# A change to a kernel

A Trainium2 kernel in Tile. Each change is traced through the code before it is run; then its result is given, and at the end why.

## The inputs

From the reference program:

~~~python
D_MODEL = 1024
BATCH = 1
SEQ = 256
DEPTH = 2
GRID_W = 64
CTX_LEN = 256
N_BRANCHES = 3
HG_HEADS = 4
HG_DK = 128
HG_DV = 128
HG_KDIM = HG_HEADS * HG_DK
HG_WIDTH = HG_HEADS * HG_DV
HG_CHUNK = 64
ATT_HEADS = 8
ATT_KV_HEADS = 2
HEAD_DIM = 64
ATT_GROUP = ATT_HEADS // ATT_KV_HEADS
ATT_WIDTH = ATT_HEADS * HEAD_DIM
ATT_KV_WIDTH = ATT_KV_HEADS * HEAD_DIM
ROPE_THETA = 10000.0
ROPE_PAIRS_AXIS = HEAD_DIM // 4
Q_BLOCK = 128
LRU_WIDTH = 512
LRU_BLOCKS = 8
LRU_BLOCK_W = LRU_WIDTH // LRU_BLOCKS
CONV_W = 4
RG_C = 8.0
D_FF = 2816
N_EXPERTS = 8
TOP_K = 2
EPS = 1e-6
IN_SIZES = (HG_KDIM, HG_KDIM, HG_KDIM, HG_WIDTH, HG_WIDTH,
            ATT_WIDTH, ATT_KV_WIDTH, ATT_KV_WIDTH,
            LRU_WIDTH, LRU_WIDTH,
            N_BRANCHES * D_MODEL)
IN_DIM = sum(IN_SIZES)
F32 = jnp.float32
kernel_name = 'hybrid_hgrn2_gqa_rglru_moe_dit'
~~~

The reference program's inputs, by name, type and shape:

~~~text
x: float32 [1, 256, 1024]
c: float32 [1, 1024]
ctx: float32 [1, 256, 1024]
c_ctx: float32 [1024]
ada_w: float32 [2, 1024, 6144]
ada_b: float32 [2, 6144]
mix_norm_w: float32 [2, 1024]
ffn_norm_w: float32 [2, 1024]
w_in: float32 [2, 1024, 7424]
hg_lb_logits: float32 [2, 2, 512]
hg_norm_w: float32 [2, 512]
q_norm_w: float32 [2, 64]
k_norm_w: float32 [2, 64]
lru_conv_w: float32 [2, 4, 512]
lru_conv_b: float32 [2, 512]
lru_wa: float32 [2, 2, 8, 64, 64]
lru_ba: float32 [2, 2, 512]
lru_wx: float32 [2, 2, 8, 64, 64]
lru_bx: float32 [2, 2, 512]
lru_lambda: float32 [2, 2, 512]
w_br_a: float32 [2, 512, 1024]
w_br_b: float32 [2, 512, 1024]
w_br_c: float32 [2, 512, 1024]
w_out: float32 [2, 1024, 1024]
ffn_w_gate: float32 [1, 1024, 2816]
ffn_w_up: float32 [1, 1024, 2816]
ffn_w_down: float32 [1, 2816, 1024]
router_w: float32 [1, 1024, 8]
moe_w_gate: float32 [1, 8, 1024, 2816]
moe_w_up: float32 [1, 8, 1024, 2816]
moe_w_down: float32 [1, 8, 2816, 1024]
final_norm_w: float32 [1024]
~~~

## The kernel

This version passes the check below. Parts that the changes do not touch are left out, as marked.

~~~python
import contextlib
import math
from contextlib import ExitStack
import numpy as np
import concourse.bass as bass
import concourse.tile as tile
from concourse import mybir
from concourse._compat import with_exitstack
F32 = mybir.dt.float32
F32R = mybir.dt.float32r
I32 = mybir.dt.int32
AF = mybir.ActivationFunctionType
ALU = mybir.AluOpType
AX = mybir.AxisListType
PSUM = bass.MemoryType.PSUM
P = 128
KD = 8
NE = 8
FT = 22
EPS = 1e-6
ACT_SETS = {AF.Exp: 6, AF.Ln: 6, AF.Sigmoid: 2, AF.Tanh: 2, AF.Silu: 18}
V_ADAB, V_MIX, V_FFN, V_FIN = 0, 96, 112, 128
V_LB, V_HGW, V_QN, V_KN = 136, 152, 160, 162
V_CW, V_CB, V_BA, V_BX, V_LAM = 164, 196, 204, 220, 236
NVEC = 252
C_ID, C_BD, C_ROT, C_COS, C_SIN = 0, 128, 256, 384, 640
C_IOTA = 896
NCST = 1024
C_I64, C_RNK, C_CAP, C_TRI, C_LT8 = (NCST + o for o in (0, 128, 192, 256, 384))
NCSM = NCST + 448
RANKS = (0, 4, 1, 5, 2, 6, 3, 7)
CAPS = (128, 64, 128, 64, 128, 64, 128, 64)
LEVELS = (0, 1, 2, 4, 8, 16)
def host_constants():
# ... lines 35 to 55 left out
    c[:, C_CAP:C_CAP + 64] = np.tile(np.array(CAPS), 8)[None]
# ... lines 57 to 67 left out
def host_layout(x, c, ctx, c_ctx, ada_w, ada_b, mix_norm_w, ffn_norm_w, w_in, hg_lb_logits, hg_norm_w,
# ... lines 69 to 71 left out
    def tiles(w, kt, cols):
        k, n = w.shape
        return w.reshape(k // (kt * P), kt, P, n // cols, cols).transpose(3, 0, 2, 1, 4).reshape(-1, P, kt * cols)
    def chan(v, n):
        return v.reshape(-1, n, P).transpose(2, 0, 1).reshape(P, -1)
    out = {}
    xs = np.concatenate([ctx[0], x[0]], axis=0)
# ... lines 79 to 87 left out
    qperm = np.concatenate([np.concatenate([heads[j], heads[4 + j]]) for j in range(4)])
    def cols(kind, h):
        if kind == "qg":
            return np.concatenate([128 * h + np.arange(128), 2048 + 128 * h + np.arange(128)])
        if kind == "f":
            return np.concatenate([512 + 128 * h + np.arange(128), 1024 + 128 * h + np.arange(128)])
        if kind == "bq":
            return 2560 + qperm[256 * h:256 * h + 256]
        base = {"v": 1536, "kv": 3072, "cx": 3328, "cg": 3840, "ma": 4352, "mb": 5376, "mc": 6400}[kind]
        return base + 256 * h + np.arange(256)
# ... lines 98 to 104 left out
    moe = np.empty((NE, 33, P, 2048), np.float32)
# ... lines 106 to 140 left out
W_IN_ORDER = [
# ... lines 142 to 145 left out
    [("cx", 0), ("cx", 1), ("v", 0), ("qg", 0), ("v", 1), ("f", 0), ("kv", 0), ("qg", 1), ("cg", 0),
     ("cg", 1), ("bq", 0), ("qg", 2), ("f", 1), ("mc", 0), ("mc", 1), ("mc", 2), ("bq", 1), ("mc", 3),
     ("qg", 3), ("f", 3), ("mb", 0), ("f", 2), ("mb", 1), ("mb", 2), ("mb", 3), ("ma", 0), ("ma", 1),
     ("ma", 2), ("ma", 3)],
]
PLAN = {
    "moe": (4, 1),
    "ps": (3, 3, 1, 1),
    "ffn": (4, 0),
    "mix": ((0, 0), (0, 1)),
    "fa": 11,
    "pre": 4,
    "hold": 5,
    "ff": (1, 1),
    "sg": 1,
    "tt": 2,
    "td": 2,
    "slots": (3, 5, 8),
    "pk": 3,
    "gd": 1,
    "sd": 8,
    "dv": ([], [4, 5, 6, 7, 8, 9, 10, 11, 12, 13, 14, 15, 16, 17, 18]),
    "al": 2,
    "pc": ((), ()),
# ... lines 170 to 173 left out
def tile_kernel(ctx: ExitStack, tc: tile.TileContext, xT, cT, cR, ada_w, w_in, w_br, w_out, ffn_gu, ffn_d, router,
                moe, lru_bd, vec, cst, lmask, outT, dbg=None):
    nc = tc.nc
    V, S, G, T = nc.vector, nc.scalar, nc.gpsimd, nc.tensor
    def dump(name, ap):
        if dbg is not None and name in dbg:
            nc.gpsimd.dma_start(dbg[name], ap)
    const = ctx.enter_context(tc.tile_pool(name="const", bufs=1))
    wpool = ctx.enter_context(tc.tile_pool(name="wpool", bufs=3))
    hpool = ctx.enter_context(tc.tile_pool(name="hpool", bufs=1))
    adp = ctx.enter_context(tc.tile_pool(name="adp", bufs=2))
    xpool = ctx.enter_context(tc.tile_pool(name="xpool", bufs=8))
    tpool = ctx.enter_context(tc.tile_pool(name="tpool", bufs=2))
    psum = ctx.enter_context(tc.tile_pool(name="psum", bufs=1, space=PSUM))
    cnt = [0]
    def nm(s):
        cnt[0] += 1
        return f"{s}_{cnt[0]}"
    def pt(tag, bufs, shape=(P, 512)):
        return psum.tile(list(shape), F32, tag=tag, name=nm(tag), bufs=bufs)
    n_pj, n_pm, n_po, n_pa = PLAN["ps"]
    def pj(shape=(P, 512)):
        return pt("pj", n_pj, shape)
    def pm(shape=(P, 512)):
        return pt("pm", n_pm, shape)
    def pa():
        return pt("pa", n_pa) if n_pa else pm()
    cs_in = const.tile([P, KD, 2], F32, name="cs_in")
    nc.sync.dma_start(cs_in, cT)
    vv = const.tile([P, NVEC], F32, name="vv")
    nc.sync.dma_start(vv, vec)
    xts = []
    for k in range(KD):
        x_t = xpool.tile([P, 512], F32, tag="xm", name=nm("x"))
# ... lines 208 to 210 left out
    cc = const.tile([P, NCST], F32, name="cc")
    lm = const.tile([P, 2, len(LEVELS), 32], I32, name="lm")
    ident = cc[:, C_ID:C_ID + P]
# ... lines 214 to 217 left out
    iota = cc[:, C_IOTA:C_IOTA + P]
    def vcol(off):
        return vv[:, off:off + 1]
    epsc = const.tile([P, 1], F32, name="epsc")
    V.memset(epsc, EPS)
    oned = const.tile([P, P], F32, name="oned")
    V.memset(oned, 1.0 / 1024.0)
    onev = const.tile([P, P], F32, name="onev")
    V.memset(onev, 1.0 / 128.0)
    def sigmoid(out, in_, bias=0.0):
        S.activation(out, in_, AF.Sigmoid, bias=bias)
    csil = const.tile([P, KD, 32], F32, name="csil")
    G.memset(csil, 0.0)
    sg = const.tile([P, KD, 2], F32, name="sg")
    sigmoid(sg, cs_in)
    V.tensor_tensor(csil[:, :, 0:2], sg, cs_in, ALU.mult)
    s8 = const.tile([P, 16], F32, name="s8")
    s8n = const.tile([P, 16], F32, name="s8n")
    lam = vv[:, V_LAM:V_LAM + 16]
    tl = tpool.tile([P, 16], F32, tag="rstd", name="tl")
    S.activation(tl, lam, AF.Abs)
    S.activation(tl, tl, AF.Exp, scale=-1.0)
    lw = tpool.tile([P, 3, 16], F32, tag="tmp", name="lw")
# ... lines 241 to 248 left out
    V.tensor_tensor(tl, tl, lw[:, 0], ALU.mult)
    V.scalar_tensor_tensor(tl, lam, 0.0, tl, ALU.min, ALU.subtract)
    V.tensor_scalar(s8, tl, 8.0, None, ALU.mult)
    V.tensor_scalar(s8n, tl, -8.0, None, ALU.mult)
    s8d = const.tile([P, 16], F32, name="s8d")
    V.tensor_scalar(s8d, tl, 16.0, None, ALU.mult)
    tiny = const.tile([P, 1], F32, name="tiny")
    V.memset(tiny, 1e-37)
    lb = const.tile([P, 4, 8], F32, name="lb")
    l0, l1 = vv[:, V_LB:V_LB + 8], vv[:, V_LB + 8:V_LB + 16]
    V.tensor_tensor(lb[:, 0], l0, l1, ALU.max)
    V.tensor_tensor(lb[:, 1], l0, lb[:, 0], ALU.subtract)
    V.tensor_tensor(lb[:, 2], l1, lb[:, 0], ALU.subtract)
    S.activation(lb[:, 1:3], lb[:, 1:3], AF.Exp)
    V.tensor_tensor(lb[:, 0], lb[:, 1], lb[:, 2], ALU.add)
    V.reciprocal(lb[:, 3], lb[:, 0])
    V.tensor_tensor(lb[:, 1], lb[:, 1], lb[:, 3], ALU.mult)
    V.tensor_tensor(lb[:, 2], lb[:, 2], lb[:, 3], ALU.mult)
    V.tensor_tensor(lb[:, 2], lb[:, 1], lb[:, 2], ALU.add)
    V.tensor_tensor(lb[:, 2], lb[:, 2], lb[:, 1], ALU.subtract)
    V.tensor_scalar(lb[:, 3], lb[:, 2], -1.0, 1.0, ALU.mult, ALU.add)
    lb_v, lb_n = lb[:, 2], lb[:, 3]
    more = {"pool": None, "raw": 0, "sp": 0, "own": []}
    turn = {"raw": 0, "sp": 0}
    def more_buffers(pool, n_raw, n_split):
        more.update(pool=pool, raw=n_raw, sp=n_split)
    def take(kind, base):
        turn[kind] += 1
        own = more["own"] if kind == "raw" else []
        return wpool if turn[kind] % (base + more[kind] + len(own)) < base else more["pool"]
    def load(ap, n=2048):
        if more["own"]:
            j = turn["raw"] % (3 + more["raw"] + len(more["own"]))
            if j in PLAN["slots"]:
                turn["raw"] += 1
                r = more["own"][PLAN["slots"].index(j)]
                nc.sync.dma_start(r[:, :n], ap)
                return r
        p = take("raw", 3)
        r = p.tile([P, 2048], F32, tag="raw", name=nm("raw"), bufs=3 if p is wpool else more["raw"])
        nc.sync.dma_start(r[:, :n], ap)
        return r
    def split(src, shape):
        p = take("sp", 2)
        n = 2 if p is wpool else more["sp"]
        hi = p.tile([P] + list(shape), F32R, tag="whi", name=nm("whi"), bufs=n)
        lo = p.tile([P] + list(shape), F32R, tag="wlo", name=nm("wlo"), bufs=n)
        with tc.high_priority():
            S.activation(hi, src, AF.Copy)
            V.tensor_tensor(lo, src, hi.bitcast(F32), ALU.subtract)
        return hi, lo
    def mm3(ps, w, h, n, first=True, last=True):
        (whi, wlo), (hhi, hlo) = w, h
        for k in range(n):
            T.matmul(ps, whi(k), hhi(k), start=first and k == 0, stop=False)
            T.matmul(ps, whi(k), hlo(k), start=False, stop=False)
            T.matmul(ps, wlo(k), hhi(k), start=False, stop=last and k == n - 1)
    def pair_fn(hi, lo, f):
        return (lambda k: f(hi, k)), (lambda k: f(lo, k))
    mods = [const.tile([P, 48, 2], F32, name=f"mods{i}") for i in range(2)]
    coefs = [[const.tile([P, KD, 2], F32, name=f"coef{i}{n}") for n in range(2)] for i in range(2)]
    def ada(i, n, raw=None):
        if raw is None:
            raw = load(ada_w[i, n])
        raw = raw.rearrange("p (k c) -> p k c", k=KD)
        ps = pm()
        for k in range(KD):
            g = k % 4
            T.matmul(ps[32 * g:32 * g + 32, :256], csil[:, k, :], raw[:, k], start=k < 4, stop=k >= 4,
                     tile_position=(0, 32 * g))
        a = tpool.tile([P, 256], F32, tag="ada", name=nm("ada"), bufs=2)
        V.tensor_copy(a, ps[:, :256])
        return lambda: ada_end(i, n, a)
    def ada_rows(i, n, rows_c, scratch):
        raw = load(ada_w[i, n]).rearrange("p (q k) -> p q k", q=2)
        o = adp.tile([P, 2, 2], F32, tag="o", name=nm("o"))
        for q in range(2):
            for r in range(2):
                V.scalar_tensor_tensor(scratch if r == 0 else raw[:, q], raw[:, q], 1.0, rows_c[:, r], ALU.mult,
                                       ALU.mult, accum_out=o[:, q, r:r + 1])
        ada_bias(i, n, o)
    def ada_end(i, n, a):
        pp = pm((P, 2, P))
        for q in range(2):
            T.transpose(pp[:, q], a[:, q * P:(q + 1) * P], ident)
        o = mods[i][:, 2 * n:2 * n + 2]
        V.tensor_reduce(o, pp.rearrange("p q (g r) -> p q r g", r=32)[:, :, 0:2], AX.X, ALU.add)
        ada_bias(i, n, o)
    def ada_bias(i, n, src):
        o = mods[i][:, 2 * n:2 * n + 2]
        bias = vv[:, V_ADAB + 48 * i + 2 * n:V_ADAB + 48 * i + 2 * n + 2, None]
        V.tensor_tensor(o, src, bias.to_broadcast([P, 2, 2]), ALU.add)
        for w, off, n0 in ((0, V_MIX + 8 * i, 4), (1, V_FFN + 8 * i, 16)):
            if n0 <= n < n0 + 4:
                q = 2 * (n - n0)
                V.scalar_tensor_tensor(coefs[i][w][:, q:q + 2], o, 1.0,
                                       vv[:, off + q:off + q + 2, None].to_broadcast([P, 2, 2]), ALU.add, ALU.mult)
    pending, early, ends, on_rows = [], [], [], []
    def filler(n=1):
        for _ in range(n):
            if pending and pending[0][1] in PLAN["dv"][pending[0][0]]:
                ada_rows(*pending.pop(0), *on_rows)
            elif pending:
                ends.append(ada(*pending.pop(0)))
                if len(ends) > 1:
                    ends.pop(0)()
    def flush():
        while ends:
            ends.pop(0)()
    def rstd_of(ps, n):
        r = tpool.tile([P, 512], F32, tag="rstd", name=nm("rstd"))
        S.activation(r[:, :n], ps[:, :n], AF.Ln, bias=epsc)
        S.activation(r[:, :n], r[:, :n], AF.Exp, scale=-0.5)
        return r
    class Norm:
        def __init__(self, n, direct=None, rows=False):
            self.n, self.k, self.direct, self.rows = n, 0, direct, rows
            if direct:
                return
            self.acc = tpool.tile([P, 512], F32, tag="rstd", name=nm("acc"))[:, :n]
        def add(self, x):
            n = self.n
            if self.direct:
                sq = tpool.tile([P, 512], F32, tag="tmp", name=nm("sq"))[:, :n]
# ... lines 373 to 381 left out
            if self.k:
                sq = tpool.tile([P, 512], F32, tag="tmp", name=nm("sq"))[:, :n]
# ... lines 384 to 399 left out
    def modulate(tiles, norm, a, sh, scratch=None):
        hi = hpool.tile([P, KD, 512], F32R, tag="hhi", name=nm("hhi"))
        lo = hpool.tile([P, KD, 512], F32R, tag="hlo", name=nm("hlo"))
# ... lines 403 to 414 left out
    BOTH = ((0, 0, 256, 1), (256, 256, 256, 0))
    def mixers(i, h, mp, new_merged):
        hhi, hlo = h
# ... lines 418 to 420 left out
        def wk(tag, bufs=1, shape=(P, 512), dt=F32):
            bufs = PLAN["b"][i].get(tag, bufs)
            return mp.tile(list(shape), dt, tag=tag, name=nm(tag), bufs=bufs)
        def project(raw, j, t0):
            w = split(raw.rearrange("p (k c) -> p k c", k=KD)[:, :, j * P:(j + 1) * P], (KD, P))
            ps = pj()
            mm3(ps[:, :512 - t0], pair_fn(*w, lambda t, k: t[:, k]),
                pair_fn(hhi, hlo, lambda t, k: t[:, k, t0:512]), KD)
            return ps
        def put_y(y, j, src):
            hi, lo = wk("yhi", 6, (P, n_o), F32R), wk("ylo", 6, (P, n_o), F32R)
            S.activation(hi, src, AF.Copy)
            V.tensor_tensor(lo, src, hi.bitcast(F32), ALU.subtract)
            y[0][j], y[1][j] = hi, lo
# ... lines 435 to 437 left out
        def silu_of(ps, tag, bufs):
            o = wk(tag, bufs, (P, n_o))
            e = tpool.tile([P, 512], F32, tag="tmp", name=nm("si"))
            with tc.high_priority():
                S.activation(o, ps[:, :n_o], AF.Copy)
            sigmoid(e[:, :n_o], o)
            V.tensor_tensor(o, o, e[:, :n_o], ALU.mult)
            return o
        def natural(ps, tag, bufs):
            vt = tpool.tile([P, 512], F32, tag="tmp", name=nm("vt"))
            with tc.high_priority():
                S.activation(vt, ps, AF.Copy)
            pp = pm((P, 4, P))
            for c in range(4):
                T.transpose(pp[:, c], vt[:, c * P:(c + 1) * P], ident)
            o = wk(tag, bufs, (P, 4, P))
            V.tensor_copy(o, pp)
            return o
# ... lines 456 to 471 left out
        def hgrn_pre(d, hd, fps):
            f, kk = wk("h_f", 3), wk("h_k", 3)
            with tc.high_priority():
                S.activation(f, fps, AF.Sigmoid)
                S.activation(kk, fps, AF.Sigmoid, scale=-1.0)
            if i == 1:
                c = 4 * d + hd
                V.tensor_scalar(f, f, lb_n[:, c:c + 1], lb_v[:, c:c + 1], ALU.mult, ALU.add)
                V.tensor_scalar(kk, kk, lb_n[:, c:c + 1], None, ALU.mult)
            return f, kk
        def hgrn_main(d, hd, f, kk, o):
            q, vn = q_sb[hd], v_nat[hd]
            order = (0, 1, 2, 3) if d == 0 else (1, 0, 3, 2)
# ... lines 485 to 494 left out
            def compact(l, b):
                if pcs[l // nb] is None:
                    pcs[l // nb] = pm((P, nb, n_c, 32))
                ps = pcs[l // nb]
                for c in range(n_c):
                    for j in range(4):
                        t0 = c * P + 32 * j
                        T.matmul(ps[32 * j:32 * j + 32, l % nb, c, :], ko[:, t0:t0 + 32], b[:, t0:t0 + 32],
                                 start=True, stop=True, tile_position=(0, 32 * j))
                V.copy_predicated(sc, lm[:, d, l, None, :].to_broadcast([P, n_c, 32]), ps[:, l % nb])
# ... lines 505 to 554 left out
        def hgrn_finish(hd, o):
            o = o[:, :n_o]
            sq = wk("h_o", 1, (P, n_o))
            S.activation(sq, o, AF.Square)
            ps = pm()
            T.matmul(ps[:, :n_o], onev, sq, start=True, stop=True)
            r = rstd_of(ps, n_o)[:, :n_o]
            V.scalar_tensor_tensor(sq, o, vcol(V_HGW + 4 * i + hd), r, ALU.mult, ALU.mult)
            V.tensor_tensor(sq, sq, g_sb[hd], ALU.mult)
            put_y(ya, hd, sq)
        def lru(j, xps):
# ... lines 566 to 580 left out
            for d in range(2):
# ... lines 582 to 588 left out
                u = xpool.tile([P, 512], F32, tag="xm", name=nm("u")) if i == 0 else wk("l_u", 6)
# ... lines 590 to 613 left out
        def lru_gate(j, gps):
            g, t = wk("l_g", 4)[:, :n_o], wk("l_a", 2)[:, :n_o]
            with tc.high_priority():
                S.activation(g, gps[:, :n_o], AF.Copy)
            S.activation(t, g, AF.Square)
            V.tensor_scalar(t, t, 0.044715, 1.0, ALU.mult, ALU.add)
            V.tensor_tensor(t, t, g, ALU.mult)
            S.activation(t, t, AF.Sigmoid, scale=2.0 * math.sqrt(2.0 / math.pi))
            V.tensor_tensor(t, t, g, ALU.mult)
            V.tensor_tensor(t, t, hs[j][:, first:], ALU.mult)
            put_y(yc, j, t)
# ... lines 625 to 639 left out
        rows = [slice(64 * hh, 64 * hh + 64) for hh in range(2)]
        def stack(src, hh, hi, lo):
            S.activation(hi, src[rows[hh]], AF.Copy)
            V.tensor_tensor(lo, src[rows[hh]], hi.bitcast(F32), ALU.subtract)
        def keys(kps):
            kf = wk("h_k", 3)
            head_norm(kps, 0, vcol(V_KN + i), kf)
            kv_sb["k"] = []
            for hh in range(2):
                hi, lo, here, there = wk("a_kh", 2, dt=F32R), wk("a_kl", 2, dt=F32R), rows[hh], rows[1 - hh]
                stack(kf, hh, hi[here], lo[here])
                S.activation(hi[there], kf[here], AF.Copy)
                S.activation(lo[there], lo[here].bitcast(F32), AF.Copy)
                kv_sb["k"].append((hi, lo))
# ... lines 654 to 663 left out
            def scores(tq, hh):
                n, ps = P * (2 if tq < 2 else 4), pm()
                (hi, lo), qh = kv_sb["k"][hh], q[hh][:, (tq - c0) * P:(tq - c0 + 1) * P]
                T.matmul(ps[:, :n], qh, hi[:, :n], start=True, stop=False)
                T.matmul(ps[:, :n], qh, lo[:, :n], start=False, stop=True)
                pss.append(ps)
# ... lines 670 to 713 left out
        for n, (kind, half) in enumerate(W_IN_ORDER[i]):
# ... lines 715 to 757 left out
        mhi = hpool.tile([P, KD, 512], F32R, tag="hhi", name=nm("mhi"))
        mlo = hpool.tile([P, KD, 512], F32R, tag="hlo", name=nm("mlo"))
# ... lines 760 to 763 left out
    def add_residual(dst, ps, i, gj, m, halves):
        for (s0, d0, w, c) in halves:
            V.scalar_tensor_tensor(dst[:, s0:s0 + w], ps[:, d0:d0 + w], mods[i][:, gj + m, c:c + 1],
                                   dst[:, s0:s0 + w], ALU.mult, ALU.add)
    def out_proj(i, mh, xt, n, halves, norm, each=None):
        for c in range(4):
            raw = load(w_out[i, c])
# ... lines 771 to 784 left out
    norm = Norm(512)
# ... lines 786 to 790 left out
    for k, tg in ((0, "hlo"), (2, "hhi")):
        raw = hpool.tile([P, 2, 2048], F32, tag=tg, name=nm("ada0"))
# ... lines 793 to 809 left out
    with tc.tile_pool(name="mix0", bufs=1) as mp:
        more_buffers(mp, *PLAN["mix"][0])
        mh = mixers(0, h, mp, lambda: xpool.tile([P, 512], F32, tag="xm", name=nm("mg")))
        more_buffers(None, 0, 0)
    xts = []
    for k in range(KD):
        x_t = xpool.tile([P, 512], F32, tag="xm", name=nm("x"))
        S.dma_start(x_t, xT[:, k, :])
        xts.append(x_t)
    norm = out_proj(0, mh, xts, 512, BOTH, Norm(512))
# ... lines 820 to 825 left out
    with tc.tile_pool(name="ffn", bufs=1) as fp:
        more_buffers(fp, *PLAN["ffn"])
        def act():
            return fp.tile([P, 512], F32, tag="act", name=nm("act"), bufs=3)
        rows_c, scratch = (fp.tile([P] + s_, F32, tag=tg, name=tg) for tg, s_ in (("rc", [2, 1024]), ("scr", [1024])))
# ... lines 831 to 834 left out
        norm = Norm(512)
        for hf in range(2):
            ahi, alo = [], []
            for t in range(11 * hf, 11 * hf + 11):
# ... lines 839 to 850 left out
                ahi.append(fp.tile([P, 512], F32R, tag="ahi", name=nm("ahi"), bufs=PLAN["fa"]))
                alo.append(fp.tile([P, 512], F32R, tag="alo", name=nm("alo"), bufs=PLAN["fa"]))
# ... lines 853 to 872 left out
    with tc.tile_pool(name="mix1", bufs=1) as mp:
        more_buffers(mp, *PLAN["mix"][1])
        h = modulate(xts, norm, coefs[1][0], mods[1][:, 0:8],
                     lambda: mp.tile([P, 512], F32, tag="h_f", name=nm("mt"), bufs=PLAN["b"][1].get("h_f", 3)))
# ... lines 877 to 883 left out
    mo = ctx.enter_context(tc.tile_pool(name="moe", bufs=1))
    filler(len(pending))
    flush()
    LAT = ((256, 0, 256, 0),)
    xl = [t[:, 256:] for t in xts]
    a2, sh2 = coefs[1][1], mods[1][:, 24:32]
    def mt(shape, tag, bufs=1, dt=F32):
        return mo.tile([P] + list(shape), dt, tag=tag, name=nm(tag), bufs=bufs)
    iota64 = cm[:, :P]
    tri, lt8 = cm[:, C_TRI - NCST:C_LT8 - NCST], cm[:, C_LT8 - NCST:NCSM - NCST]
    rnk, cap = (cm[:, o - NCST:o - NCST + 64].rearrange("p (s e) -> p s e", e=NE) for o in (C_RNK, C_CAP))
    eid = iota[:, None, :NE].to_broadcast([P, NE, NE])
    rta, rts, rtc = mt((KD, NE), "rta"), mt((KD, NE), "rts"), mt((NE,), "rtc")
    V.tensor_tensor(rta, rt, a2[:, :, 0:1].to_broadcast([P, KD, NE]), ALU.mult)
    V.tensor_tensor(rts, rt, sh2[:, :, 0:1].to_broadcast([P, KD, NE]), ALU.mult)
    pc = pm((P, KD, NE))
    T.matmul(pc, onev, rts, start=True, stop=True)
    V.tensor_reduce(rtc, pc.rearrange("p k e -> p e k"), AX.X, ALU.add)
    V.tensor_scalar(rtc, rtc, 128.0, None, ALU.mult)
    pl = pt("po", 1, (P, 2, NE))
    pqs = [pm((P, 4, P)) for _ in range(4)]
    def rows_of(m):
        for t in range(2):
            T.matmul(pl[:, t], xl[m][:, t * P:(t + 1) * P], rta[:, m], start=m + t == 0, stop=m == KD - 1,
                     skip_group_check=True)
            T.transpose(pqs[2 * t + m // 4][:, m % 4], xl[m][:, t * P:(t + 1) * P], ident)
    S.activation(mt((1,), "most"), epsc, AF.Exp)
    norm = out_proj(1, mh, xts, 256, LAT, Norm(256, rows=True), rows_of)
    for k in range(KD):
        dump(f"x3_{k}", xts[k])
    with tc.high_priority():
        lg = mt((2, NE), "lg")
        for t in range(2):
            V.scalar_tensor_tensor(lg[:, t], pl[:, t], norm.r[:, t:t + 1], rtc, ALU.mult, ALU.add)
        gt, eq = mt((2, NE, NE), "gt"), mt((2, NE, NE), "eq")
        lj, le = lg[:, :, None, :].to_broadcast([P, 2, NE, NE]), lg[:, :, :, None].to_broadcast([P, 2, NE, NE])
        V.tensor_tensor(gt, lj, le, ALU.is_gt)
        V.tensor_tensor(eq, lj, le, ALU.is_equal)
        V.tensor_tensor(eq, eq, lt8.rearrange("p (e j) -> p e j", j=NE)[:, None].to_broadcast([P, 2, NE, NE]), ALU.mult)
        V.tensor_tensor(gt, gt, eq, ALU.add)
        sel, wgt, pos = mt((2, NE), "sel"), mt((2, NE), "wgt"), mt((2, NE), "pos")
        V.tensor_reduce(sel, gt, AX.X, ALU.add)
        V.tensor_scalar(sel, sel, 1.5, None, ALU.is_lt)
        mx = mt((4, 2), "mx")
        V.tensor_reduce(mx[:, 0], lg, AX.X, ALU.max)
        V.tensor_tensor(wgt, lg, mx[:, 0, :, None].to_broadcast([P, 2, NE]), ALU.subtract)
        S.activation(wgt, wgt, AF.Exp)
        V.tensor_tensor(wgt, wgt, sel, ALU.mult)
        V.tensor_reduce(mx[:, 1], wgt, AX.X, ALU.add)
        V.reciprocal(mx[:, 2], mx[:, 1])
        V.tensor_tensor(wgt, wgt, mx[:, 2, :, None].to_broadcast([P, 2, NE]), ALU.mult)
        pp = pm((P, 3, NE))
        T.matmul(pp[:, 0:2], tri, sel, start=True, stop=False)
        T.matmul(pp[:, 1], onev, sel[:, 0], start=False, stop=True)
        V.tensor_scalar(pos, pp[:, 0:2], 128.0, None, ALU.mult)
    hn = [mt((2, 1024), "hn0", 1, F32R), mt((2, 1024), "hn1", 1, F32R)]
    for t in range(2):
        for q in range(2):
            hv, lv = (x[:, t, 512 * q:512 * q + 512].rearrange("p (k c) -> p k c", k=4) for x in hn)
            r = norm.r[:, t:t + 1]
            S.activation(hv, pqs[2 * t + q], AF.Copy, scale=r)
            V.scalar_tensor_tensor(lv, pqs[2 * t + q], r, hv.bitcast(F32), ALU.mult, ALU.subtract)
    pp = pm((P, 3, NE))
    T.matmul(pp[:, 2], onev, sel[:, 0], start=True, stop=False)
    T.matmul(pp[:, 2], onev, sel[:, 1], start=False, stop=True)
    cnt_, rk = mt((NE,), "cnt"), mt((NE,), "rtc")
    rgq = mt((2, NE, NE), "eq")
    rg, rq = rgq[:, 0], rgq[:, 1]
    with tc.high_priority():
        V.tensor_scalar(cnt_, pp[:, 2], 128.0, None, ALU.mult)
        V.tensor_copy(rk, cnt_)
        V.tensor_scalar(rk[:, 0:1], cnt_[:, 0:1], 1024.0, None, ALU.add)
        rj, re_ = rk[:, None, :].to_broadcast([P, NE, NE]), rk[:, :, None].to_broadcast([P, NE, NE])
        V.tensor_tensor(rg, rj, re_, ALU.is_gt)
        V.tensor_tensor(rq, rj, re_, ALU.is_equal)
        V.tensor_tensor(rq, rq, lt8.rearrange("p (e j) -> p e j", j=NE), ALU.mult)
        V.tensor_tensor(rg, rg, rq, ALU.add)
        rank = mt((NE,), "rank")
        V.tensor_reduce(rank, rg, AX.X, ALU.add)
        at = mt((NE, NE), "rts")
        V.tensor_tensor(at, rnk, rank[:, None, :].to_broadcast([P, NE, NE]), ALU.is_equal)
        chosen = []
        for src in (sel, pos, wgt):
            w3 = mt((2, NE, NE), "gt")
            V.tensor_tensor(w3, at[:, None].to_broadcast([P, 2, NE, NE]), src[:, :, None, :].to_broadcast([P, 2, NE, NE]),
                            ALU.mult)
            chosen.append(mt((2, NE), "by" + str(len(chosen))))
            V.tensor_reduce(chosen[-1], w3, AX.X, ALU.add)
        sel_s, pos_s, wgt_s = chosen
        num = mt((NE,), "mx")
        V.tensor_tensor(rq, at, eid, ALU.mult)
        V.tensor_reduce(num, rq, AX.X, ALU.add)
        V.tensor_scalar(num, num, 0.0, float(NE - 1), ALU.max, ALU.min)
        num_i = mt((NE,), "num_i", 1, I32)
        V.tensor_copy(num_i, num)
    cape = mt((NE,), "cape")
    V.tensor_tensor(rq, at.rearrange("p s e -> p e s"), cap, ALU.mult)
    V.tensor_reduce(cape, rq, AX.X, ALU.add)
    V.tensor_tensor(cnt_, cnt_, cape, ALU.subtract)
    most = mt((1,), "most")
    V.tensor_reduce(most, cnt_, AX.X, ALU.max)
    V.tensor_scalar(most, most, 0.0, 256.0, ALU.max, ALU.min)
    most_i = mt((1,), "most_i", 1, I32)
    V.tensor_copy(most_i, most)
    DOWN = [(0, k) for k in range(FT)] + [(1, 20), (1, 21)] + [(1, k) for k in range(20)]
    PARTS = ((0, 0), (0, 1), (1, 0), (1, 1))
    xg = mt((2, KD, P), "xg", 1, F32R)
    whole = hpool.tile([P, 2, 2048], F32, tag="hhi", name="whole")
    xs = whole[:, 0, :512].rearrange("p (k c) -> p k c", k=KD)
    a64 = whole[:, 0, 512:].rearrange("p (g q c) -> p g q c", g=6, q=2)
    more_buffers(mo, *PLAN["moe"])
    own = hpool.tile([P, 2, 2048], F32, tag="hlo", name="own")
    more["own"] = [own[:, 0], whole[:, 1], own[:, 1]]
    home = {}
    def home_of(s_):
        if s_ == 0:
            return 0
        if s_ not in home:
            home[s_] = nc.values_load(num_i[0:1, s_:s_ + 1], engines=[mybir.EngineType.SP], min_val=0, max_val=NE - 1,
                                      skip_runtime_bounds_check_because="clamped to 0..7 before it is stored")
        return home[s_]
    def pick(pr):
        oh = mt((2, 2, P), "oh", 1, F32R)
        for t in range(2):
            for ee in range(2):
                e = 2 * pr + ee
                V.tensor_scalar(oh[:, t, ee], iota64 if ee else iota, pos_s[:, t, e:e + 1], sel_s[:, t, e:e + 1],
                                ALU.is_equal, ALU.mult)
        return oh
    def gather(k, oh, turns):
        pg = pm()[:, :192]
        for n, (s_, t) in enumerate(PARTS):
            T.matmul(pg, hn[s_][:, t, k * P:(k + 1) * P], oh[:, t].rearrange("p e s -> p (e s)")[:, :192],
                     start=n == 0, stop=n == 3)
        x = tpool.tile([P, 512], F32, tag="tmp", name=nm("x"))[:, :P]
        with tc.high_priority():
            for o, src in ((x, pg[:, :P]), (xs[:, k], pg[:, P:])):
                if turns and k % 2:
                    V.tensor_scalar(o, src, a2[:, k, 0:1], sh2[:, k, 0:1], ALU.mult, ALU.add)
                else:
                    S.activation(o, src, AF.Identity, scale=a2[:, k, 0:1], bias=sh2[:, k, 0:1])
            S.activation(xg[:, 0, k], x, AF.Copy)
            V.tensor_tensor(xg[:, 1, k], x, xg[:, 0, k].bitcast(F32), ALU.subtract)
    def scatter_rows(pr, oh):
        ohf = oh.bitcast(F32)
        pw = pm((P, 2))
        ws = mt((2,), "ws", 2)
        pt_ = pm((P, 2, 2, P))
        oT = mt((2, 2, P), "oT", 1, F32R)
        for ee in range(2):
            for t in range(2):
                T.matmul(pw[:, ee:ee + 1], ohf[:, t, ee], wgt_s[:, t, 2 * pr + ee:2 * pr + ee + 1],
                         start=t == 0, stop=t == 1)
                T.transpose(pt_[:, ee, t], ohf[:, t, ee], ident)
        V.tensor_copy(ws, pw)
        S.activation(oT, pt_, AF.Copy)
        return ws, oT
    def expert(e, oh, st, choose, early):
        pr, ee = divmod(e, 2)
        at_ = home_of(e)
        if ee:
            return expert64(e, at_, oh, st, choose, early)
        xv = [xg[:, s_] for s_ in range(2)]
        aT, turn_ = [], []
        for g in range(6):
# ... lines 1049 to 1051 left out
            for u in range(2):
                ps = pj() if g % 2 else pt(("po", "pa")[u], 1)
                for c in range(8 // kc):
                    n = 4 * g + 2 * u + c if g < 5 else 20 + u
                    raw = load(moe[at_, n]).rearrange("p (k c) -> p k c", k=kc)
                    for k0 in range(0, kc, kc // 2):
                        if turn_ and 4 * (kc * c + k0) >= kc * PLAN["tt"]:
                            turn_.pop()()
                        hi, lo = split(raw[:, k0:k0 + kc // 2], (kc // 2, w))
                        for k in range(kc // 2):
                            kk = kc * c + k0 + k
                            T.matmul(ps[:, :w], xv[0][:, kk], hi[:, k], start=kk == 0, stop=False)
                            T.matmul(ps[:, :w], xv[1][:, kk], hi[:, k], start=False, stop=False)
                            T.matmul(ps[:, :w], xv[0][:, kk], lo[:, k], start=False, stop=kk == 7)
                pss.append(ps)
            a = tpool.tile([P, 512], F32, tag="rstd", name=nm("act"))
            S.activation(a[:, :w], pss[0][:, :w], AF.Silu)
            V.tensor_tensor(a[:, :w], a[:, :w], pss[1][:, :w], ALU.mult)
            def turned(a=a, nt=w // P):
                pq = pm((P, 4, P))
                for q in range(nt):
                    T.transpose(pq[:, q], a[:, q * P:(q + 1) * P], ident)
                hi, lo = mt((4, P), "ahi", 6, F32R), mt((4, P), "alo", 6, F32R)
                S.activation(hi[:, :nt], pq[:, :nt], AF.Copy)
                V.tensor_tensor(lo[:, :nt], pq[:, :nt], hi[:, :nt].bitcast(F32), ALU.subtract)
                aT.append((hi, lo))
            turn_.append(turned)
            if g == PLAN["pk"]:
                choose()
            if g == PLAN["sg"]:
                if late:
                    late.pop()()
                st.update(zip(("ws", "oT"), scatter_rows(pr, oh)))
        pd = [pm(), pm()]
        for c in range(11):
            raw = load(moe[at_, 22 + c]).rearrange("p (k c) -> p k c", k=4)
            early(c - PLAN["gd"])
            for k in range(4):
                h_, kk = DOWN[4 * c + k]
                if turn_ and 4 * c + k == 2 * PLAN["td"]:
                    turn_.pop()()
                if k % 2 == 0:
                    hi, lo = split(raw[:, k:k + 2], (2, 512))
                ahi, alo = (x[:, kk % 4] for x in aT[kk // 4])
                first, last = (kk == 0, kk == 21) if h_ == 0 else (kk == 20, kk == 19)
                T.matmul(pd[h_], ahi, hi[:, k % 2], start=first, stop=False)
                T.matmul(pd[h_], alo, hi[:, k % 2], start=False, stop=False)
                T.matmul(pd[h_], ahi, lo[:, k % 2], start=False, stop=last)
            if c == PLAN["sd"]:
                scatter(e, 0, pd[0], st["ws"], st["oT"])
        late.append(lambda: scatter(e, 1, pd[1], st["ws"], st["oT"]))
    def expert64(e, at_, oh, st, choose, early):
        aT, turn_ = {}, []
        for g in range(6):
            w = 512 if g < 5 else 256
            kc, hw = (4 if g < 5 else 8), w // 2
            ps = pj((P, 2, 256))
            for u in range(2):
                for c in range(8 // kc):
                    raw = load(moe[at_, 4 * g + 2 * u + c if g < 5 else 20 + u]).rearrange("p (k c) -> p k c", k=kc)
                    for k in range(kc):
                        kk = kc * c + k
                        for h_ in range(2):
                            T.matmul(ps[64 * h_:64 * h_ + 64, u, :hw], xs[:, kk], raw[:, k, h_ * hw:(h_ + 1) * hw],
                                     start=u + kk == 0, stop=u == 1 and kk == 7, tile_position=(0, 64 * h_),
                                     skip_group_check=True)
                    if turn_:
                        turn_.pop()()
            a = tpool.tile([P, 512], F32, tag="rstd", name=nm("act"))[:, :hw]
            S.activation(a, ps[:, 0, :hw], AF.Silu)
            V.tensor_tensor(a, a, ps[:, 1, :hw], ALU.mult)
            def turned(a=a, g=g, nt=hw // P):
                pq = pm((P, 4, P))
                for q in range(nt):
                    T.transpose(pq[:, q], a[:, q * P:(q + 1) * P], ident)
                o = a64[:, g]
                S.activation(o[:, :nt], pq[:, :nt], AF.Copy)
                for h_ in range(2):
                    for q in range(nt):
                        aT[4 * g + nt * h_ + q] = o[:, q, 64 * h_:64 * h_ + 64]
            turn_.append(turned)
            if g == PLAN["pk"]:
                choose()
            if g == PLAN["sg"] and late:
                late.pop()()
        if e == NE - 1:
            S.activation(mt((1,), "most"), a[:, 0:1], AF.Exp, scale=0.0)
        pd = [pm(), pm()]
        for c in range(11):
            raw = load(moe[at_, 22 + c]).rearrange("p (k c) -> p k c", k=4)
            early(c - PLAN["gd"])
            for k in range(4):
                h_, kk = DOWN[4 * c + k]
                if turn_ and c == 1:
                    turn_.pop()()
                r = kk % 2
                first, last = (kk < 2, kk >= 20) if h_ == 0 else (kk >= 20, 18 <= kk < 20)
                T.matmul(pd[h_][64 * r:64 * r + 64], aT[kk], raw[:, k], start=first, stop=last,
                         tile_position=(0, 64 * r), skip_group_check=True)
            if c == PLAN["sd"]:
                scatter(e, 0, pd[0], st["ws"], st["oT"])
        late.append(lambda: scatter(e, 1, pd[1], st["ws"], st["oT"]))
    def scatter(e, h_, pd, ws, oT):
        ee = e % 2
        ov = oT[:, ee].rearrange("p t c -> p (t c)")
        y = mt((2, 512), "y", 1, F32R)
        S.activation(y[:, 0], pd, AF.Copy, scale=ws[:, ee:ee + 1])
        V.scalar_tensor_tensor(y[:, 1], pd, ws[:, ee:ee + 1], y[:, 0].bitcast(F32), ALU.mult, ALU.subtract)
        for m in range(0, 4, 2):
            ps = pm((P, 2, 256))
            for q in range(2):
                for s_ in range(2):
                    T.matmul(ps[:, q], y[:, s_, (m + q) * P:(m + q + 1) * P], ov, start=s_ == 0, stop=s_ == 1)
            for q in range(2):
                x = xl[4 * h_ + m + q]
                V.scalar_tensor_tensor(x, ps[:, q], mods[1][:, 40 + 4 * h_ + m + q, 0:1], x, ALU.mult, ALU.add)
                if e == NE - 1:
                    norm.add(x)
    def write_out():
        out_t = mt((KD, 256), "raw", PLAN["moe"][0])
        for k in range(KD):
            V.scalar_tensor_tensor(out_t[:, k], xl[k], vcol(V_FIN + k), norm.r, ALU.mult, ALU.mult)
            if k % 2:
                nc.sync.dma_start(outT[:, k - 1:k + 1], out_t[:, k - 1:k + 1])
    norm = Norm(256, lambda: pt("po", 1))
    late, ohs = [], [pick(0)]
    for k in range(KD):
        gather(k, ohs[0], True)
    for pr in range(4):
        st = {}
        for ee in range(2):
            def choose():
                if ee and pr < 3:
                    ohs.append(pick(pr + 1))
            def ahead(k):
                if ee and pr < 3 and 0 <= k < KD:
                    gather(k, ohs[pr + 1], False)
            expert(2 * pr + ee, ohs[pr], st, choose, ahead)
    late.pop()()
    more["own"] = []
    write_out()
    n_most = nc.values_load(most_i[0:1, 0:1], min_val=0, max_val=256)
    with tc.If(n_most > 0):
        for e in range(NE):
            oh = mt((2, P), "oh", 1)
            shp = mt((2,), "ws", 2)
            V.tensor_scalar(shp, pos[:, :, e], cape[:, e:e + 1], None, ALU.subtract)
            for t in range(2):
                V.tensor_scalar(oh[:, t], iota, shp[:, t:t + 1], sel[:, t, e:e + 1], ALU.is_equal, ALU.mult)
            xe = hpool.tile([P, KD, P], F32, tag="hhi", name=nm("xe"))
            for k in range(KD):
                pg = pm()
                for n, (s_, t) in enumerate(PARTS):
                    T.matmul(pg[:, :P], hn[s_][:, t, k * P:(k + 1) * P].bitcast(F32), oh[:, t],
                             start=n == 0, stop=n == 3)
                S.activation(xe[:, k], pg[:, :P], AF.Identity, scale=a2[:, k, 0:1], bias=sh2[:, k, 0:1])
            pw = pm((P, 2))
            ws = mt((2,), "ws", 2)
            po_ = pm((P, 2, P))
            oT = mt((2, P), "oT", 1)
            for t in range(2):
                T.matmul(pw[:, 0:1], oh[:, t], wgt[:, t, e:e + 1], start=t == 0, stop=t == 1)
                T.transpose(po_[:, t], oh[:, t], ident)
            V.tensor_copy(ws[:, 0:1], pw[:, 0:1])
            V.tensor_copy(oT, po_)
            ae = hpool.tile([P, FT, P], F32, tag="hlo", name=nm("ae"))
            for g in range(6):
# ... lines 1219 to 1221 left out
                for u in range(2):
                    ps = pj()
                    for c in range(8 // kc):
                        n = 4 * g + 2 * u + c if g < 5 else 20 + u
                        raw = load(moe[e, n]).rearrange("p (k c) -> p k c", k=kc)
                        for k in range(kc):
                            kk = kc * c + k
                            T.matmul(ps[:, :w], xe[:, kk], raw[:, k], start=kk == 0, stop=kk == 7)
                    pss.append(ps)
                a = tpool.tile([P, 512], F32, tag="rstd", name=nm("act"))
# ... lines 1232 to 1253 left out
        norm = Norm(256, pm)
# ... lines 1255 to 1257 left out
def place_act_tables(nc):
    for block in nc.main_func.blocks:
        cur, at = None, 0
        for ins in list(block.instructions):
            if isinstance(ins, mybir.InstActivation) and ins.func in ACT_SETS and ACT_SETS[ins.func] != cur:
                cur = ACT_SETS[ins.func]
                block.instructions.insert(at, mybir.InstLoadActFuncSet(
                    name=nc.get_next_instruction_name(), engine=mybir.EngineType.Activation, act_func_set_id=cur))
                at += 1
            at += 1
_INS = ["xT", "cT", "cR", "ada_w", "w_in", "w_br", "w_out", "ffn_gu", "ffn_d", "router", "moe", "lru_bd", "vec", "cst",
        "lmask"]
def kernel(**inputs):
# ... lines 1271 to 1276 left out
    for name in _INS:
        a = np.ascontiguousarray(packed[name])
        arrays[f"in_{name}_dram"] = a
        args.append(nc.dram_tensor(f"in_{name}_dram", a.shape, mybir.dt.from_np(a.dtype), kind="ExternalInput").ap())
    args.append(nc.dram_tensor("out_0_dram", (P, KD, 256), F32, kind="ExternalOutput").ap())
# ... lines 1282 to 1288 left out
~~~

## The check

Each version is built for the chip and then run in the instruction-level simulator with its race detector on. The run must end, and the outputs must be finite and agree with the reference within bounds. A version can fail by a data race, a semaphore race, a deadlock, NaN or inf, wrong values, a read of memory that it has not written, or a refusal by the build. The simulator fills memory that was never written with NaN and refuses most reads of bytes that still belong to an earlier tile. Tile gives a tile its slot at its first write; tiles of one tag take their slots in the order in which the code first writes them, while other ready work may be reordered; a deadlock over slots is found when the kernel is built.

## Change 1, to the kernel above

~~~diff
--- before.py
+++ after.py
@@ -149,7 +149,7 @@
      ("ma", 2), ("ma", 3)],
 ]
 PLAN = {
-    "moe": (4, 1),
+    "moe": (5, 1),
     "ps": (3, 3, 1, 1),
     "ffn": (4, 0),
     "mix": ((0, 0), (0, 1)),
@@ -160,7 +160,7 @@
     "sg": 1,
     "tt": 2,
     "td": 2,
-    "slots": (3, 5, 8),
+    "ring": "mmmmmwww0123",
     "pk": 3,
     "gd": 1,
     "sd": 8,
@@ -268,24 +268,23 @@
     V.tensor_tensor(lb[:, 2], lb[:, 2], lb[:, 1], ALU.subtract)
     V.tensor_scalar(lb[:, 3], lb[:, 2], -1.0, 1.0, ALU.mult, ALU.add)
     lb_v, lb_n = lb[:, 2], lb[:, 3]
-    more = {"pool": None, "raw": 0, "sp": 0, "own": []}
+    more = {"pool": None, "raw": 0, "sp": 0, "own": [], "ring": ""}
     turn = {"raw": 0, "sp": 0}
     def more_buffers(pool, n_raw, n_split):
         more.update(pool=pool, raw=n_raw, sp=n_split)
     def take(kind, base):
         turn[kind] += 1
-        own = more["own"] if kind == "raw" else []
-        return wpool if turn[kind] % (base + more[kind] + len(own)) < base else more["pool"]
+        return wpool if turn[kind] % (base + more[kind]) < base else more["pool"]
     def load(ap, n=2048):
-        if more["own"]:
-            j = turn["raw"] % (3 + more["raw"] + len(more["own"]))
-            if j in PLAN["slots"]:
-                turn["raw"] += 1
-                r = more["own"][PLAN["slots"].index(j)]
-                nc.sync.dma_start(r[:, :n], ap)
-                return r
-        p = take("raw", 3)
-        r = p.tile([P, 2048], F32, tag="raw", name=nm("raw"), bufs=3 if p is wpool else more["raw"])
+        if more["ring"]:
+            kind = more["ring"][turn["raw"] % len(more["ring"])]
+            turn["raw"] += 1
+            p = {"w": wpool, "m": more["pool"]}.get(kind)
+            r = more["own"][int(kind)] if p is None else None
+        else:
+            p, r = take("raw", 3), None
+        if r is None:
+            r = p.tile([P, 2048], F32, tag="raw", name=nm("raw"), bufs=3 if p is wpool else more["raw"])
         nc.sync.dma_start(r[:, :n], ap)
         return r
     def split(src, shape):
@@ -901,8 +900,10 @@
     V.tensor_reduce(rtc, pc.rearrange("p k e -> p e k"), AX.X, ALU.add)
     V.tensor_scalar(rtc, rtc, 128.0, None, ALU.mult)
     pl = pt("po", 1, (P, 2, NE))
-    pqs = [pm((P, 4, P)) for _ in range(4)]
+    pqs = [pm((P, 4, P)) for _ in range(3)]
     def rows_of(m):
+        if m == 4:
+            pqs.append(pj((P, 4, P)))
         for t in range(2):
             T.matmul(pl[:, t], xl[m][:, t * P:(t + 1) * P], rta[:, m], start=m + t == 0, stop=m == KD - 1,
                      skip_group_check=True)
@@ -936,13 +937,57 @@
         T.matmul(pp[:, 0:2], tri, sel, start=True, stop=False)
         T.matmul(pp[:, 1], onev, sel[:, 0], start=False, stop=True)
         V.tensor_scalar(pos, pp[:, 0:2], 128.0, None, ALU.mult)
-    hn = [mt((2, 1024), "hn0", 1, F32R), mt((2, 1024), "hn1", 1, F32R)]
+    hn = mt((2, 1024), "hn")
     for t in range(2):
         for q in range(2):
-            hv, lv = (x[:, t, 512 * q:512 * q + 512].rearrange("p (k c) -> p k c", k=4) for x in hn)
-            r = norm.r[:, t:t + 1]
-            S.activation(hv, pqs[2 * t + q], AF.Copy, scale=r)
-            V.scalar_tensor_tensor(lv, pqs[2 * t + q], r, hv.bitcast(F32), ALU.mult, ALU.subtract)
+            S.activation(hn[:, t, 512 * q:512 * q + 512].rearrange("p (k c) -> p k c", k=4), pqs[2 * t + q], AF.Copy,
+                         scale=norm.r[:, t:t + 1])
+    DOWN = [(0, k) for k in range(FT)] + [(1, 20), (1, 21)] + [(1, k) for k in range(20)]
+    xg = mt((2, KD, P), "xg", 1, F32R)
+    xs = [xts[k // 4][:, 64 * (k % 4):64 * (k % 4) + 64] for k in range(KD)]
+    a64 = [xts[2 + g][:, :256].rearrange("p (q c) -> p q c", q=2) for g in range(6)]
+    whole = hpool.tile([P, 2, 2048], F32, tag="hhi", name="whole")
+    own = hpool.tile([P, 2, 2048], F32, tag="hlo", name="own")
+    more_buffers(mo, *PLAN["moe"])
+    more.update(own=[own[:, 0], whole[:, 0], own[:, 1], whole[:, 1]], ring=PLAN["ring"])
+    turn["raw"] = 0
+    home = {}
+    def home_of(s_):
+        if s_ == 0:
+            return 0
+        if s_ not in home:
+            home[s_] = nc.values_load(num_i[0:1, s_:s_ + 1], engines=[mybir.EngineType.SP], min_val=0, max_val=NE - 1,
+                                      skip_runtime_bounds_check_because="clamped to 0..7 before it is stored")
+        return home[s_]
+    def pick(pr, parts=(0, 1), oh=None):
+        oh = mt((2, 2, P), "oh") if oh is None else oh
+        for t in range(2):
+            for ee in parts:
+                e = 2 * pr + ee
+                ps_, se = (pos, sel) if e == 0 else (pos_s, sel_s)
+                V.tensor_scalar(oh[:, t, ee], iota64 if ee else iota, ps_[:, t, e:e + 1], se[:, t, e:e + 1],
+                                ALU.is_equal, ALU.mult)
+        return oh
+    def gather(k, oh, parts=(0, 1), turns=False):
+        lo, hi = P * parts[0], P + (P // 2) * parts[-1]
+        pg = pm()[:, :hi - lo]
+        for t in range(2):
+            T.matmul(pg, hn[:, t, k * P:(k + 1) * P], oh[:, t].rearrange("p e s -> p (e s)")[:, lo:hi],
+                     start=t == 0, stop=t == 1)
+        with tc.high_priority():
+            x = tpool.tile([P, 512], F32, tag="tmp", name=nm("x"))[:, :P] if 0 in parts else None
+            for ee in parts:
+                o, src = (x, pg[:, :P]) if ee == 0 else (xs[k], pg[:, P - lo:])
+                if turns and k % 2:
+                    V.tensor_scalar(o, src, a2[:, k, 0:1], sh2[:, k, 0:1], ALU.mult, ALU.add)
+                else:
+                    S.activation(o, src, AF.Identity, scale=a2[:, k, 0:1], bias=sh2[:, k, 0:1])
+            if 0 in parts:
+                S.activation(xg[:, 0, k], x, AF.Copy)
+                V.tensor_tensor(xg[:, 1, k], x, xg[:, 0, k].bitcast(F32), ALU.subtract)
+    ohs = [pick(0, (0,))]
+    for k in range(KD):
+        gather(k, ohs[0], (0,), True)
     pp = pm((P, 3, NE))
     T.matmul(pp[:, 2], onev, sel[:, 0], start=True, stop=False)
     T.matmul(pp[:, 2], onev, sel[:, 1], start=False, stop=True)
@@ -985,56 +1030,16 @@
     V.tensor_scalar(most, most, 0.0, 256.0, ALU.max, ALU.min)
     most_i = mt((1,), "most_i", 1, I32)
     V.tensor_copy(most_i, most)
-    DOWN = [(0, k) for k in range(FT)] + [(1, 20), (1, 21)] + [(1, k) for k in range(20)]
-    PARTS = ((0, 0), (0, 1), (1, 0), (1, 1))
-    xg = mt((2, KD, P), "xg", 1, F32R)
-    whole = hpool.tile([P, 2, 2048], F32, tag="hhi", name="whole")
-    xs = whole[:, 0, :512].rearrange("p (k c) -> p k c", k=KD)
-    a64 = whole[:, 0, 512:].rearrange("p (g q c) -> p g q c", g=6, q=2)
-    more_buffers(mo, *PLAN["moe"])
-    own = hpool.tile([P, 2, 2048], F32, tag="hlo", name="own")
-    more["own"] = [own[:, 0], whole[:, 1], own[:, 1]]
-    home = {}
-    def home_of(s_):
-        if s_ == 0:
-            return 0
-        if s_ not in home:
-            home[s_] = nc.values_load(num_i[0:1, s_:s_ + 1], engines=[mybir.EngineType.SP], min_val=0, max_val=NE - 1,
-                                      skip_runtime_bounds_check_because="clamped to 0..7 before it is stored")
-        return home[s_]
-    def pick(pr):
-        oh = mt((2, 2, P), "oh", 1, F32R)
-        for t in range(2):
-            for ee in range(2):
-                e = 2 * pr + ee
-                V.tensor_scalar(oh[:, t, ee], iota64 if ee else iota, pos_s[:, t, e:e + 1], sel_s[:, t, e:e + 1],
-                                ALU.is_equal, ALU.mult)
-        return oh
-    def gather(k, oh, turns):
-        pg = pm()[:, :192]
-        for n, (s_, t) in enumerate(PARTS):
-            T.matmul(pg, hn[s_][:, t, k * P:(k + 1) * P], oh[:, t].rearrange("p e s -> p (e s)")[:, :192],
-                     start=n == 0, stop=n == 3)
-        x = tpool.tile([P, 512], F32, tag="tmp", name=nm("x"))[:, :P]
-        with tc.high_priority():
-            for o, src in ((x, pg[:, :P]), (xs[:, k], pg[:, P:])):
-                if turns and k % 2:
-                    V.tensor_scalar(o, src, a2[:, k, 0:1], sh2[:, k, 0:1], ALU.mult, ALU.add)
-                else:
-                    S.activation(o, src, AF.Identity, scale=a2[:, k, 0:1], bias=sh2[:, k, 0:1])
-            S.activation(xg[:, 0, k], x, AF.Copy)
-            V.tensor_tensor(xg[:, 1, k], x, xg[:, 0, k].bitcast(F32), ALU.subtract)
     def scatter_rows(pr, oh):
-        ohf = oh.bitcast(F32)
         pw = pm((P, 2))
         ws = mt((2,), "ws", 2)
         pt_ = pm((P, 2, 2, P))
         oT = mt((2, 2, P), "oT", 1, F32R)
         for ee in range(2):
             for t in range(2):
-                T.matmul(pw[:, ee:ee + 1], ohf[:, t, ee], wgt_s[:, t, 2 * pr + ee:2 * pr + ee + 1],
+                T.matmul(pw[:, ee:ee + 1], oh[:, t, ee], wgt_s[:, t, 2 * pr + ee:2 * pr + ee + 1],
                          start=t == 0, stop=t == 1)
-                T.transpose(pt_[:, ee, t], ohf[:, t, ee], ident)
+                T.transpose(pt_[:, ee, t], oh[:, t, ee], ident)
         V.tensor_copy(ws, pw)
         S.activation(oT, pt_, AF.Copy)
         return ws, oT
@@ -1112,7 +1117,7 @@
                     for k in range(kc):
                         kk = kc * c + k
                         for h_ in range(2):
-                            T.matmul(ps[64 * h_:64 * h_ + 64, u, :hw], xs[:, kk], raw[:, k, h_ * hw:(h_ + 1) * hw],
+                            T.matmul(ps[64 * h_:64 * h_ + 64, u, :hw], xs[kk], raw[:, k, h_ * hw:(h_ + 1) * hw],
                                      start=u + kk == 0, stop=u == 1 and kk == 7, tile_position=(0, 64 * h_),
                                      skip_group_check=True)
                     if turn_:
@@ -1124,7 +1129,7 @@
                 pq = pm((P, 4, P))
                 for q in range(nt):
                     T.transpose(pq[:, q], a[:, q * P:(q + 1) * P], ident)
-                o = a64[:, g]
+                o = a64[g]
                 S.activation(o[:, :nt], pq[:, :nt], AF.Copy)
                 for h_ in range(2):
                     for q in range(nt):
@@ -1174,21 +1179,23 @@
             if k % 2:
                 nc.sync.dma_start(outT[:, k - 1:k + 1], out_t[:, k - 1:k + 1])
     norm = Norm(256, lambda: pt("po", 1))
-    late, ohs = [], [pick(0)]
-    for k in range(KD):
-        gather(k, ohs[0], True)
+    late = []
     for pr in range(4):
         st = {}
         for ee in range(2):
             def choose():
                 if ee and pr < 3:
                     ohs.append(pick(pr + 1))
+                elif pr + ee == 0:
+                    pick(0, (1,), ohs[0])
+                    for k in range(KD):
+                        gather(k, ohs[0], (1,))
             def ahead(k):
                 if ee and pr < 3 and 0 <= k < KD:
-                    gather(k, ohs[pr + 1], False)
+                    gather(k, ohs[pr + 1])
             expert(2 * pr + ee, ohs[pr], st, choose, ahead)
     late.pop()()
-    more["own"] = []
+    more["ring"] = ""
     write_out()
     n_most = nc.values_load(most_i[0:1, 0:1], min_val=0, max_val=256)
     with tc.If(n_most > 0):
@@ -1201,9 +1208,8 @@
             xe = hpool.tile([P, KD, P], F32, tag="hhi", name=nm("xe"))
             for k in range(KD):
                 pg = pm()
-                for n, (s_, t) in enumerate(PARTS):
-                    T.matmul(pg[:, :P], hn[s_][:, t, k * P:(k + 1) * P].bitcast(F32), oh[:, t],
-                             start=n == 0, stop=n == 3)
+                for t in range(2):
+                    T.matmul(pg[:, :P], hn[:, t, k * P:(k + 1) * P], oh[:, t], start=t == 0, stop=t == 1)
                 S.activation(xe[:, k], pg[:, :P], AF.Identity, scale=a2[:, k, 0:1], bias=sh2[:, k, 0:1])
             pw = pm((P, 2))
             ws = mt((2,), "ws", 2)
~~~

### Trace

1. Hunks in diff order.
   - `PLAN`: `"moe"` goes from (4, 1) to (5, 1). `"slots"` is replaced by `"ring": "mmmmmwww0123"`. `"sg": 1` and `"pk": 3` are context lines.
   - `load`/`take`: a 12-character ring picks the pool tag `raw` or one of four fixed views.
   - `pqs`: three `pm` tiles, and a fourth from `pj` appended at m = 4.
   - `hn`: one F32 tile [P, 2, 1024] in place of two F32R tiles.
   - `xg`, `whole`, `own`, `home_of`, `pick` and `gather` move ahead of the ranking. `xs` and `a64` become views of `xts` columns 0:256.
   - `pick`/`gather` take `parts`; expert 0 is picked and gathered early.
   - `scatter_rows` reads `oh` without a bitcast.
   - `expert64` indexes the lists `xs[kk]` and `a64[g]`.
   - Driver: `choose` for expert 0 does the deferred ee = 1 pick and gather.
   - Overflow branch: two matmuls per k instead of four.

2. Ring. `turn["raw"] = 0` is set with the ring. Trips 0 to 4 give `m` with bufs = `more["raw"]` = 5, trips 5 to 7 give `wpool` with 3, and trips 8 to 11 give `more["own"][0..3]`. Trip 12 is `m` again. Each fixed view recurs after 12 loads, and its reuse is an ordinary tracked write after reads of the same tile. `{"w":..., "m":...}.get("0")` is None, so `int("0")` indexes `own`. Four entries exist. After the experts `more["ring"] = ""` sends `load` to `take`, with period 3 + 5 = 8. `write_out` asks for tag `raw` with 5 bufs and 8 × 256 × 4 = 8192 bytes, the same as a raw tile.

3. Space. One more raw buffer adds 8192 bytes per partition. `hn0` and `hn1` were 2 × 8192 and `hn` is 8192. `oh` stays 2 × 2 × 128 × 4 = 2048 bytes. In the printed lines the moe pool does not grow.

4. `pqs` indices. `2 * t + m // 4` gives 0 and 2 for m < 4, and 1 and 3 for m ≥ 4. With three tiles made first and one appended at m = 4, before the t loop, index 3 exists when it is used. Each tile is 512 fp32, which is one bank. Could holding one `pj` bank stall `out_proj`? Three `pj` banks exist, so two remain for other tiles while the fourth `pqs` waits for `norm.r`. The middle of `out_proj` is left out, so no more is claimed there. The previous code wanted four `pm` tiles from three banks, so `pm` demand falls.

5. `xs` and `a64`. `xs[k]` takes 64 columns at 64·(k mod 4) of `xts[0]` or `xts[1]`, reaching column 256 at k = 3 and 7. `a64[g]` is columns 0:256 of `xts[2..7]`, viewed as 2 × 128. `xl` is `t[:, 256:]`, so the ranges are disjoint. Are the context columns still wanted? The printed final stages use `xl`, and `out_proj(1, ...)` is called with `LAT`, whose destination begins at 256; any earlier readers use the same tiles and are ordered as tracked accesses. `turned` writes `o[:, :nt]` with nt = 2 for g < 5 and 1 for g = 5, and `aT` reads only those parts.

6. Early use of expert 0. Is slot 0 expert 0, so that `pos` and `sel` may replace `pos_s` and `sel_s`? `rk[:, 0:1]` is the count plus 1024, so expert 0 has rank 0, and `RANKS` begins with 0. `home_of(0)` returns 0 as well. The conditional evaluates `pos_s` only for e ≠ 0, so no unbound name is met in the first `pick(0, (0,))`.

7. Early gather. With parts (0,), lo = 0 and hi = 128 + 64·0 = 128. The matmul reads `oh` columns 0:128, which is ee = 0 only, for t = 0 and 1. Both are written by `pick(0, (0,))`. With parts (1,), lo = 128, hi = 192, and `pg[:, P - lo:]` starts at 0 with width 64, matching `xs[k]`. With (0, 1), lo = 0, hi = 192, and `pg[:, 128:]` is 64 wide. Both operands are F32, so the pair is consistent.

8. Who writes `oh[:, t, 1]` for pair 0, and when? `ohs = [pick(0, (0,))]` allocates the tile and writes only `oh[:, t, 0]`. The other half is written by `pick(0, (1,), ohs[0])`, which stands in `choose`. In `expert`, `choose` is called under `if g == PLAN["pk"]`, with `"pk": 3`. Run by hand for e = 0 (pr = 0, ee = 0, not the `expert64` path):
   - g = 0: neither branch is taken.
   - g = 1: equal to `PLAN["sg"]`, so `st.update(zip(("ws", "oT"), scatter_rows(pr, oh)))` runs with `oh = ohs[0]`.
   - g = 2: neither.
   - g = 3: `choose()` runs, and `pr + ee == 0` reaches `pick(0, (1,), ohs[0])`.

   So `scatter_rows` is traced two rounds before the write of the second half.

9. What does `scatter_rows` read there? `for ee in range(2): for t in range(2):` with `T.matmul(pw[:, ee:ee + 1], oh[:, t, ee], ...)` and `T.transpose(pt_[:, ee, t], oh[:, t, ee], ident)`. At ee = 1 these take `oh[:, 0, 1]` and `oh[:, 1, 1]`, 2 × 512 bytes on each partition. Could the scheduler put the g = 3 write first? Dependencies follow the code order: the read is traced first, so the later `pick` is a write after that read and must wait for it. No order legal for Tile supplies the values.

10. Could those bytes hold something valid anyway? Tag `oh` has one buffer in pool `moe`, and pair 0's is its first tile. The pool is entered after `mix1` has been used, so its bytes either were never written or remain from an earlier tile. Neither is data of this tile. In the old code `pick(0)` wrote both halves before `expert(0)`, so the same `scatter_rows` position was covered; the diff removed that. For pairs 1 to 3, `pick(pr + 1)` writes both halves ahead of time, so only pair 0 is hit.

11. Consequence if the read went through: `oT[:, 1]` and `ws[:, 1]` for expert 1's scatter would be built from NaN or foreign bytes, and `st` is not rebuilt in `expert64`. The read itself, on the tensor engine in expert 0's round 1, precedes any such output.

12. Remaining places. The overflow branch reads the single `hn` with t in 0..1 and start/stop at t = 0 and 1, consistent with the fp32 tile. Lines 170 to 173 of `PLAN` and 1049 to 1051 of `expert` are left out; the printed `"sg"`, `"pk"` and the two `if` lines are what decides.

13. Weighing. The half-written `oh` of pair 0, read by `scatter_rows` at g = 1 and filled only at g = 3, is certain on every schedule. No build refusal or slot cycle is shown earlier. The forecast is a read of memory that was not written for this tile, met before NaN could reach an output.

Verdict before the run: it reads memory that it has not written, or goes out of bounds (chance of passing: 4 in 100).

### Result

The version read memory that it had not written, or went out of bounds.

~~~text
RuntimeError: Attempt to read data for sbuf tensor oh_2121_13079 (id: 1589) accessed memory that's potentially conflicting with
  - l_bd_1410_8729 (line 422, id: 1068)
~~~

## Trying a fix

Step 8 found this fault: `scatter_rows` at g = 1 reads `oh[:, t, 1]`, which `choose` fills at g = 3. The message's `oh_2121_13079` is that tile, and `l_bd_1410_8729` is the earlier tile of step 10 whose bytes lie there. Expert 0's call has to follow its `choose`.

~~~diff
--- before.py
+++ after.py
@@ -1084,5 +1084,5 @@
             if g == PLAN["pk"]:
                 choose()
-            if g == PLAN["sg"]:
+            if g == PLAN["sg" if e else "pk"]:
                 if late:
                     late.pop()()
~~~

For e = 0 both branches now fire at g = 3, and `choose` stands first, so both halves of `oh` are written before the matmuls and transposes read them. `late` is empty there, and `ws` and `oT` are wanted only at c = 8. Later experts keep their order. The eight gathers, `pw` and `pt_` now follow one another through three `pm` banks, each gather freeing its bank. Faults in code that the first run never reached remain the main risk. Chance of passing: 87 in 100.

The patched version passed the check.

The pass confirms that calling `scatter_rows` for expert 0 after `choose` cures the fault; the patched version was not run on a chip. It gives up the call's place in round 1. "has to follow" is too strong: `pick(0, (1,), ohs[0])` could instead move ahead of g = 1. "only at c = 8" is false: `late.append(lambda: scatter(e, 1, ...` and expert 1 use `ws` and `oT` later.

## Why change 1 failed

The rule comes from the code's order and the message: in most reads, every part of a tile that is read must be written earlier in the trace, for Tile orders a later write after the read. Before the change, `pick(0)` filled both halves ahead of `expert(0)`. On a chip expert 1's `ws` and `oT` would be formed from another tile's bytes, so its scatter would be wrong: harm by the code, not run.

The trace in hindsight. Steps 8 to 10 decided it, and they hold. The result settles step 10's either-or: the bytes belonged to an earlier tile rather than being untouched. It also bears out that no build refusal comes first. The patched version leaves the ring, `pqs`, `xs`, `a64` and the early pick and gather of expert 0 as they were, and it passes in the simulator. Step 4 on `pj` demand and step 5 on earlier readers of `xts` rested partly on left-out parts of `out_proj`.

To carry over. When a change splits the filling of one tile into an early and a late part, list every reader of any of the late part and compare, by loop trip and by order within the trip, where the late write and each reader are called.
